# A change to a kernel

A Trainium2 kernel in Tile for eight cores. Each change is traced through the code before it is run; then its result is given, and at the end why.

## The inputs

From the reference program:

~~~python
D_MODEL = 1024
BATCH = 1
SEQ = 256
DEPTH = 2
EPS = 1e-6
ROPE_THETA = 10000.0
BLOCK = 128
MLA_HEADS = 4
MLA_Q_RANK = 256
MLA_KV_RANK = 128
MLA_NOPE = 128
MLA_ROPE = 64
MLA_V = 128
MLA_QK = MLA_NOPE + MLA_ROPE
MLA_WIDTH = MLA_HEADS * MLA_V
SWA_HEADS = 8
SWA_KV_HEADS = 2
SWA_HEAD_DIM = 64
WINDOW = 128
SWA_WIDTH = SWA_HEADS * SWA_HEAD_DIM
MIX_WIDTH = MLA_WIDTH + SWA_WIDTH
IN_SPLITS = (MLA_Q_RANK, MLA_KV_RANK, MLA_ROPE,
             SWA_HEADS * SWA_HEAD_DIM, SWA_KV_HEADS * SWA_HEAD_DIM, SWA_KV_HEADS * SWA_HEAD_DIM)
IN_COLS = sum(IN_SPLITS)
D_FF = 2816
kernel_name = "hybrid_mla_swa_sink_macaron"
_drawn_inputs = setup_float32
def setup_float32(seed: int = 0) -> dict:
    key = jax.random.key(0)
    ks = iter(jax.random.split(key, 32))
    def w(shape, fan_in):
        return jax.random.normal(next(ks), shape, jnp.float32) * (fan_in ** -0.5)
    def gain(shape):
        return 1.0 + 0.02 * jax.random.normal(next(ks), shape, jnp.float32)
    L = DEPTH
    return {
        "x": jax.random.normal(next(ks), (BATCH, SEQ, D_MODEL), jnp.float32),
        "ffn1_norm": gain((L, D_MODEL)),
        "ffn1_w_gate": w((L, D_MODEL, D_FF), D_MODEL),
        "ffn1_w_up": w((L, D_MODEL, D_FF), D_MODEL),
        "ffn1_w_down": w((L, D_FF, D_MODEL), D_FF),
        "mix_norm": gain((L, D_MODEL)),
        "w_in": w((L, D_MODEL, IN_COLS), D_MODEL),
        "mla_q_a_norm": gain((L, MLA_Q_RANK)),
        "mla_w_q_b": w((L, MLA_Q_RANK, MLA_HEADS * MLA_QK), MLA_Q_RANK),
        "mla_kv_a_norm": gain((L, MLA_KV_RANK)),
        "mla_w_kv_b": w((L, MLA_KV_RANK, MLA_HEADS * (MLA_NOPE + MLA_V)), MLA_KV_RANK),
        "mla_q_norm": gain((L, MLA_QK)),
        "mla_k_norm": gain((L, MLA_QK)),
        "swa_q_norm": gain((L, SWA_HEAD_DIM)),
        "swa_k_norm": gain((L, SWA_HEAD_DIM)),
        "swa_sinks": 0.5 * jax.random.normal(next(ks), (L, SWA_HEADS), jnp.float32),
        "mla_out_norm": gain((L, MLA_WIDTH)),
        "swa_out_norm": gain((L, SWA_WIDTH)),
        "w_o": w((L, MIX_WIDTH, D_MODEL), MIX_WIDTH),
        "ffn2_norm": gain((L, D_MODEL)),
        "ffn2_w_gate": w((L, D_MODEL, D_FF), D_MODEL),
        "ffn2_w_up": w((L, D_MODEL, D_FF), D_MODEL),
        "ffn2_w_down": w((L, D_FF, D_MODEL), D_FF),
    }
def setup_float32(seed=0):
    import zlib
    import numpy as np
    out = dict(_drawn_inputs(seed))
    spreads = {}
    factors = {'ffn1_norm': 4.358,
     'mla_q_a_norm': 6.119,
     'mla_kv_a_norm': 3.104,
     'mla_q_norm': 6.181,
     'mla_k_norm': 6.209,
     'swa_q_norm': 6.41,
     'swa_k_norm': 6.016,
     'swa_sinks': 30.481,
     'mla_out_norm': 11.49,
     'swa_out_norm': 11.419,
     'ffn2_norm': 7.879}
    for name, (base, spread) in spreads.items():
        noise = np.random.default_rng([zlib.crc32(name.encode()), seed]).standard_normal(out[name].shape)
        drawn = base * np.exp(spread * noise) if base else spread * noise
        out[name] = __import__('jax').numpy.asarray(drawn.astype(out[name].dtype))
    for name, factor in factors.items():
        out[name] = (out[name] * factor).astype(out[name].dtype)
    return out
def setup_inputs():
    return {k: jnp.asarray(v).astype(jnp.bfloat16) for k, v in setup_float32(0).items()}
~~~

## The kernel

This version passes the check below.

~~~python
import numpy as np
import ml_dtypes
from concourse import mybir
import concourse.bass as bass
BF = mybir.dt.bfloat16
F16 = mybir.dt.float16
F32 = mybir.dt.float32
ALU = mybir.AluOpType
ACTF = mybir.ActivationFunctionType
AXX = mybir.AxisListType.X
CORES = ("core_a", "core_b", "hbm")
EPS = 1e-6
FT = (128, 128, 96)
WARM = 0.55
LAT = None
def input_shard_spec():
    return {
        "ffn1_w_gate": (None, None, CORES),
        "ffn1_w_up": (None, None, CORES),
        "ffn1_w_down": (None, CORES, None),
        "ffn2_w_gate": (None, None, CORES),
        "ffn2_w_up": (None, None, CORES),
        "ffn2_w_down": (None, CORES, None),
        "mla_w_q_b": (None, None, ("core_a", "core_b")),
        "mla_w_kv_b": (None, None, ("core_a", "core_b")),
        "swa_sinks": (None, CORES),
    }
def _consts():
    p = np.arange(128)
    ident = np.eye(128, dtype=np.float32)
    neg = np.float32(-1e30)
    prev = np.where(p[None, :] > p[:, None], 0.0, neg)
    diag = np.where(p[None, :] <= p[:, None], 0.0, neg)
    fold = np.zeros((128, 128), np.float32)
    for i in range(64):
        for a in (i, i + 64):
            for b in (i, i + 64):
                fold[a, b] = 1.0
    blk = np.zeros((128, 128), np.float32)
    blk[:64, :64] = 1.0
    blk[64:, 64:] = 1.0
    cb = np.concatenate([ident, prev, diag, fold, blk], 1).astype(ml_dtypes.bfloat16)
    pos = np.arange(256, dtype=np.float32)
    inv = (1.0 / (np.float32(10000.0) ** (np.arange(0, 64, 2, dtype=np.float32) / 64))).astype(np.float32)
    ang = (pos[:, None] * inv[None, :]).astype(np.float32)
    cos, sin = np.cos(ang).T, np.sin(ang).T
    trig = np.concatenate([cos, cos, -sin, sin], 0).astype(np.float32)
    return cb, np.ascontiguousarray(trig)
def kernel(tc, ins, outs):
    nc = tc.nc
    out = outs[0]
    V, S, T, G = nc.vector, nc.scalar, nc.tensor, nc.gpsimd
    cb_np, trig_np = _consts()
    cb_d = nc.inline_tensor(cb_np, name="cst_bf")
    trig_d = nc.inline_tensor(trig_np, name="cst_trig")
    pid = nc.sync.partition_id()
    S.preload_act_table_set("natural_log_exp_and_others")
    with (
        tc.sbuf_pool(name="w", bufs=1) as wp,
        tc.sbuf_pool(name="wk", bufs=2) as wk,
        tc.psum_pool(name="pa", bufs=4) as pa,
        tc.psum_pool(name="ps", bufs=3) as ps,
        tc.psum_pool(name="pw", bufs=1) as pw,
    ):
        NR = 72
        rows = wp.tile([NR, 128], BF, name="rows")
        V.memset(rows[:], 0.0)
        xt = [wp.tile([128, 1024], BF, name=f"xt{b}") for b in range(2)]
        cb = wp.tile([128, 640], BF, name="cb")
        rows0 = wp.tile([8, 128], BF, name="rows0")
        nc.scalar.dma_start(out=rows0[:], in_=ins["ffn1_norm"][0].rearrange("(a p) -> a p", p=128))
        nc.sync.dma_start(out=xt[0][:], in_=ins["x"][0, 0:128, :])
        nc.sync.dma_start(out=cb[:, 0:128], in_=cb_d[:, 0:128])
        ident, maskp, foldm, blkm = cb[:, 0:128], cb[:, 128:384], cb[:, 384:512], cb[:, 512:640]
        rows2 = wp.tile([16, 128], BF, name="rows2")
        sk = wp.tile([1, 2], BF, name="sk")
        trig = wp.tile([128, 256], F32, name="trig")
        def load_rows():
            def ld(r, n, ap, c0=0, c1=128):
                nc.sync.dma_start(out=rows[r:r + n, c0:c1], in_=ap)
            ld(0, 16, ins["ffn1_norm"][:, :].rearrange("l (a p) -> (l a) p", p=128))
            ld(16, 16, ins["mix_norm"][:, :].rearrange("l (a p) -> (l a) p", p=128))
            ld(32, 16, ins["ffn2_norm"][:, :].rearrange("l (a p) -> (l a) p", p=128))
            ld(48, 4, ins["mla_q_a_norm"][:, :].rearrange("l (a p) -> (l a) p", p=128))
            ld(52, 2, ins["mla_kv_a_norm"][:, :])
            ld(54, 2, ins["mla_q_norm"][:, 0:128])
            ld(56, 2, ins["mla_k_norm"][:, 0:128])
            for r0, nm, o in ((64, "mla_q_norm", 128), (66, "mla_k_norm", 128), (68, "swa_q_norm", 0), (70, "swa_k_norm", 0)):
                ld(r0, 2, ins[nm][:, o:o + 64], 0, 64)
            V.tensor_copy(rows[64:72, 64:96], rows[64:72, 32:64])
            V.tensor_copy(rows[64:72, 96:128], rows[64:72, 0:32])
            nc.sync.dma_start(out=trig[:], in_=trig_d[:, :])
            nc.sync.dma_start(out=rows2[:, 0:64], in_=ins["mla_out_norm"][:, :].rearrange("l (a p) -> (l a) p", p=64))
            nc.sync.dma_start(out=rows2[:, 64:128], in_=ins["swa_out_norm"][:, :].rearrange("l (a p) -> (l a) p", p=64))
            nc.sync.dma_start(out=sk[:], in_=ins["swa_sinks"][:, :].rearrange("l o -> o l"))
        xo = wp.tile([32, 1024], BF, name="xo")
        WG, WU, WD = {}, {}, {}
        pending, posts = [], []
        def soon(fn, now):
            if now:
                fn()
            else:
                posts.append(fn)
        def run_posts():
            while posts:
                posts.pop(0)()
        def fetch(behind=None, us=2.6):
            while pending and us >= pending[0][0]:
                t, fn, _ = pending.pop(0)
                us -= t
                d = fn()
                if behind is not None:
                    tc.add_manual_dep(
                        d.ins, behind.ins.name,
                        mybir.DependencyInfo(mybir.DependencyClass.Sync, mybir.DependencyReason.DATA),
                        reason="weights queue behind the exchange")
        def need(key):
            while any(p[2] == key for p in pending):
                fetch(None, pending[0][0])
        def piece(key, us, out_, in_, post=None):
            def go():
                d = nc.sync.dma_start(out=out_, in_=in_)
                if post is not None:
                    soon(post, key[0] == 0)
                return d
            pending.append((us, go, key))
        def load_ffn(l, w, first=False):
            nm = f"ffn{w}"
            for D, k in ((WG, "gate"), (WU, "up")):
                t = wp.tile([128, 8, 384], BF, name=f"W{k}{l}{w}", tag=f"W{k}", bufs=2)
                soon(lambda t=t: G.memset(t[:, :, 352:384], 0.0), l == 0)
                src = ins[f"{nm}_w_{k}"][l].rearrange("(a p) f -> p a f", p=128)
                D[l, w] = t
                if first:
                    nc.sync.dma_start(out=t[:, :, 0:352], in_=src)
                    if k == "gate":
                        nc.sync.dma_start(out=xt[1][:], in_=ins["x"][0, 128:256, :])
                        nc.sync.dma_start(out=cb[:, 128:640], in_=cb_d[:, 128:640])
                else:
                    for a in (0, 4):
                        piece((l, w), 1.1, t[:, a:a + 4, 0:352], src[:, a:a + 4])
            t = wp.tile([128, 3, 1024], BF, name=f"Wd{l}{w}", tag="Wd", bufs=2)
            src = ins[f"{nm}_w_down"][l]
            if first:
                nc.sync.dma_start(out=t[:, 0:2, :], in_=src[0:256, :].rearrange("(a p) d -> p a d", p=128))
                nc.sync.dma_start(out=t[0:96, 2, :], in_=src[256:352, :])
            else:
                for a in range(3):
                    P = FT[a]
                    piece((l, w), 0.8, t[0:P, a, :], src[128 * a:128 * a + P, :])
            WD[l, w] = t
        WIN, WQB, WKV, WO = {}, {}, {}, {}
        def load_mix(l):
            q = wp.tile([128, 2, 256], BF, name=f"WQB{l}")
            kv = wp.tile([128, 192], BF, name=f"WKV{l}")
            WQB[l], WKV[l] = q, kv
            if l == 0:
                WQB[l] = wp.tile([128, 2, 256], F32, name="WQB32")
                WKV[l] = wp.tile([128, 192], F32, name="WKV32")
            def qpost():
                G.tensor_copy(q[:, :, 192:224], q[:, :, 160:192])
                G.tensor_copy(q[:, :, 224:256], q[:, :, 128:160])
                if l == 0:
                    G.tensor_copy(WQB[l][:], q[:])
            def kvpost():
                if l == 0:
                    G.tensor_copy(WKV[l][:], kv[:])
            w = wp.tile([128, 8, 832], BF, name=f"WIN{l}", tag="WIN")
            src = ins["w_in"][l].rearrange("(a p) f -> p a f", p=128)
            def swap(o):
                def go():
                    G.tensor_copy(w[:, :, o + 64:o + 96], w[:, :, o + 32:o + 64])
                    G.tensor_copy(w[:, :, o + 96:o + 128], w[:, :, o:o + 32])
                return go
            piece((l, 'm'), 0.73, w[:, :, 448:512], src[:, :, bass.ds(pid * 64 + 448, 64)], swap(448))
            piece((l, 'm'), 0.73, w[:, :, 576:640], src[:, :, bass.ds((pid // 4) * 64 + 960, 64)], swap(576))
            piece((l, 'm'), 0.73, w[:, :, 704:768], src[:, :, 384:448], swap(704))
            for a in (0, 4):
                piece((l, 'm'), 1.2, w[:, a:a + 4, 0:384], src[:, a:a + 4, 0:384])
            piece((l, 'm'), 0.73, w[:, :, 384:448], src[:, :, bass.ds((pid // 4) * 64 + 1088, 64)])
            piece((l, 'm'), 0.55, q[:, :, 0:192], ins["mla_w_q_b"][l].rearrange("(a p) f -> p a f", p=128), qpost)
            piece((l, 'm'), 0.18, kv[:, 0:128], ins["mla_w_kv_b"][l][:, 0:128])
            piece((l, 'm'), 0.09, kv[:, 128:192], ins["mla_w_kv_b"][l][:, bass.ds((pid % 2) * 64 + 128, 64)], kvpost)
            WIN[l] = w
            o = wp.tile([128, 8, 1024], BF, name=f"WO{l}", tag="WO")
            for r in (0, 4):
                for b in (0, 1):
                    piece((l, 'o'), 1.57, o[64 * b:64 * b + 64, r:r + 4], ins["w_o"][l][512 * b:512 * b + 512, :].rearrange("(r p) d -> p r d", p=64)[:, r:r + 4])
            WO[l] = o
        load_ffn(0, 1, True)
        for h in range(2):
            nc.sync.dma_start(out=xo[16 * h:16 * h + 16, :], in_=ins["x"][0, bass.ds(pid * 16 + 128 * h, 16), :])
        load_rows()
        load_mix(0)
        load_ffn(0, 2)
        fetch(None, 10.0)
        def const(nm, dt, val=None, src=None):
            t = wp.tile([128, 128], dt, name=nm)
            if src is None:
                V.memset(t[:], val)
            else:
                V.tensor_copy(t[:], src)
            return t[:]
        ones = const("ones", BF, 1.0)
        ones16 = const("ones16", F16, 1.0)
        halves16 = const("halves16", F16, 0.5)
        epst = wp.tile([128, 1], F32, name="epst")
        V.memset(epst[:], EPS)
        def rsq(o, i, scale=1.0, bias=None):
            if bias is None:
                S.activation(o, i, ACTF.Ln, scale=scale)
            else:
                S.activation(o, i, ACTF.Ln, scale=scale, bias=bias)
            S.activation(o, o, ACTF.Exp, scale=-0.5)
        SQ = 1.0 / 16
        SS = 256.0
        warm = pw.tile([128, 256], F32, name="warm")
        wsrc = wp.tile([128, 256], BF, name="wsrc")
        V.memset(wsrc[:], 1.0)
        def keep_warm(n):
            for _ in range(n):
                T.matmul(warm[:], ones, wsrc[:], start=True, stop=True)
        keep_warm(17)
        g0ps = ps.tile([128, 8], BF, name="g0ps", tag="s")
        T.transpose(g0ps[:], rows0[:], ident[0:8, 0:8])
        gc0 = wp.tile([128, 8], F32, name="gc0")
        V.tensor_copy(gc0[:], g0ps[:])
        def bc(ap, n):
            return ap.unsqueeze(2).to_broadcast([128, ap.shape[1], n])
        XT, R0 = {}, {}
        def prelude(b):
            tp = pa.tile([128, 8, 128], BF, name="tp", tag="a")
            for dt in range(8):
                T.transpose(tp[:, dt, :], xt[b][:, 128 * dt:128 * dt + 128], ident)
            X0 = wp.tile([128, 2, 8, 128], BF, name=f"XT{b}")
            xg0 = wk.tile([128, 8, 128], F32, name="xg0", tag="big", bufs=1)
            for c in (slice(0, 4), slice(4, 8)):
                V.tensor_tensor(xg0[:, c], tp[:, c], bc(gc0[:, c], 128), ALU.mult)
                S.activation(X0[:, 0, c], xg0[:, c], ACTF.Copy)
                V.tensor_tensor(X0[:, 1, c], xg0[:, c], X0[:, 0, c], ALU.subtract)
            sq = wk.tile([128, 8, 128], BF, name="sq0", tag="Y")
            S.activation(sq[:], tp[:], ACTF.Square)
            XT[b] = X0
            return sq
        def prelude_r(b, sq):
            mp = ps.tile([128, 128], F32, name="mp0", tag="s")
            for dt in range(8):
                T.matmul(mp[:], ones, sq[:, dt, :], start=(dt == 0), stop=(dt == 7))
            r0 = wp.tile([128, 128], F32, name=f"r0_{b}")
            rsq(r0[:], mp[:], 1.0 / 1024, epst[:])
            R0[b] = r0
        X = {}
        gc = wp.tile([128, NR], F32, name="gc")
        gout = wp.tile([128, 16], F32, name="gout")
        sink = wp.tile([128, 2], F32, name="sink")
        nsink = wp.tile([128, 2], F32, name="nsink")
        gqk = wp.tile([128, 2], F32, name="gqk")
        ident16 = wp.tile([128, 128], F16, name="ident16")[:]
        blk16 = wp.tile([128, 128], F16, name="blk16")[:]
        fold = {0: wp.tile([128, 128], F32, name="fold32")[:], 1: wp.tile([128, 128], F16, name="fold16")[:]}
        def prelude2():
            for t, c in ((ident16, ident), (blk16, blkm), (fold[0], foldm), (fold[1], foldm)):
                V.tensor_copy(t, c)
            gps = ps.tile([128, NR], BF, name="gps", tag="s")
            T.transpose(gps[:], rows[:], ident[0:NR, 0:NR])
            V.tensor_copy(gc[:], gps[:])
            xop = ps.tile([128, 8, 32], BF, name="xop", tag="s")
            for dt in range(8):
                T.transpose(xop[:, dt, :], xo[:, 128 * dt:128 * dt + 128], ident[0:32, 0:32])
            for h in range(2):
                X[h] = wp.tile([128, 8, 16], F32, name=f"X0_{h}")
                V.tensor_copy(X[h][:], xop[:, :, 16 * h:16 * h + 16])
            g2ps = ps.tile([128, 16], BF, name="g2ps", tag="s")
            T.transpose(g2ps[:], rows2[:], ident[0:16, 0:16])
            V.tensor_copy(gout[:], g2ps[:])
            skp = ps.tile([128, 2], F32, name="skp", tag="s")
            T.matmul(skp[:], ones[0:1, :], sk[:], start=True, stop=True)
            V.tensor_copy(sink[:], skp[:])
            V.tensor_scalar(nsink[:], sink[:], -1.0, None, ALU.mult)
            V.scalar_tensor_tensor(gqk[:], gc[:, 54:56], 192.0 ** -0.5, gc[:, 56:58], ALU.mult, ALU.mult)
        TR, TQ = {}, {}
        def tables(l, V, hs=(0, 1)):
            if l not in TR:
                TR[l] = wp.tile([128, 2, 3, 128], F32, name=f"TR{l}", tag="TR")
                TQ[l] = wp.tile([128, 2, 2, 128], F32, name=f"TQ{l}", tag="TQ")
            tr, tq = TR[l], TQ[l]
            for h in hs:
                tg = trig[:, 128 * h:128 * h + 128]
                V.tensor_scalar(tr[:, h, 0, :], tg, gc[:, 68 + l:69 + l], 0.125, ALU.mult, ALU.mult)
                V.tensor_scalar(tr[:, h, 1, :], tg, gc[:, 70 + l:71 + l], None, ALU.mult)
                V.tensor_scalar(tr[:, h, 2, :], tg, gc[:, 66 + l:67 + l], None, ALU.mult)
                V.tensor_copy(tq[:, h, 0, :], gqk[:, l:l + 1].to_broadcast([128, 128]))
                V.tensor_scalar(tq[:, h, 1, :], tg, gc[:, 64 + l:65 + l], 192.0 ** -0.5, ALU.mult, ALU.mult)
        stages = [(l, s) for l in range(2) for s in ("f1", "mx", "f2")]
        RS, AGX = {}, {}
        for (l, s) in stages:
            for h in range(2):
                k = (l, s, h)
                RS[k] = wp.tile([128, 8, 16 if s == "mx" else 128], F32 if (l, s) == (0, "f1") else F16, name=f"RS{l}{s}{h}")
                if (l, s) == stages[-1]:
                    AGX[k] = wp.tile([128, 1024], BF, name=f"AGX{l}{s}{h}")
                else:
                    AGX[k] = wp.tile([128, 8, 1, 8, 16], F16, name=f"AGX{l}{s}{h}")
        shared = [t[:] for d in (RS, AGX) for t in d.values()]
        with tc.collective(replica_groups=[list(range(8))], shared_outs=shared, sems=24) as cc:
            sems = iter(cc.sems)
            def a2a(dst, src):
                sem = next(sems)
                cc.remote_dma_broadcast_einops(dst, src, remote_sem=sem, rearrange="R p S f -> S p R f")
                cc.wait_inc(sem, 16, acquire=[dst])
            def ag(dst, src, pat="R p f -> S p R f"):
                sem = next(sems)
                cc.remote_dma_broadcast_einops(dst, src, remote_sem=sem, repeat=pat)
                cc.wait_inc(sem, 16, acquire=[dst])
            def ffn_up(l, w, h, xins, rB):
                if (l, w) != (0, 1):
                    need((l, w))
                bulk[h] = True
                g = pa.tile([128, 384], F32, name="g", tag="a")
                u = pa.tile([128, 384], F32, name="u", tag="a")
                nq = len(xins(0))
                def up(dst, W):
                    for t in range(3):
                        for dt in range(8):
                            xs = xins(dt)
                            for j, xx in enumerate(xs):
                                T.matmul(dst[:, 128 * t:128 * t + 128], W[:, dt, 128 * t:128 * t + 128], xx,
                                         start=(dt == 0 and j == 0), stop=(dt == 7 and j == len(xs) - 1))
                        if t < 2:
                            yield (0.53 * nq, 0.0)
                yield from up(g, WG[l, w])
                yield (0.53 * nq, 0.0)
                if rB is None and (l, w) == (0, 1):
                    prelude_r(h, SQ0[h])
                    rB = R0[h][:]
                r3 = None if rB is None else rB.unsqueeze(1).to_broadcast([128, 3, 128])
                def v3(t):
                    return t[:].rearrange("p (t n) -> p t n", t=3)
                gs = wk.tile([128, 384], F32, name="gs")
                th = wk.tile([128, 384], F32, name="th")
                if rB is not None:
                    V.tensor_tensor(v3(gs), v3(g), r3, ALU.mult)
                    S.activation(th[:], gs[:], ACTF.Exp, scale=-1.0)
                else:
                    S.activation(th[:], g[:], ACTF.Exp, scale=-1.0)
                    V.tensor_scalar(gs[:], g[:], 1.0 / 16, None, ALU.mult)
                V.tensor_scalar(th[:], th[:], 1e18, None, ALU.min)
                yield from up(u, WU[l, w])
                S.activation(th[:], th[:], ACTF.Ln, bias=1.0)
                S.activation(th[:], th[:], ACTF.Exp, scale=-1.0)
                bulk[h] = False
                yield (0.53 * nq, 0.2)
                V.tensor_tensor(gs[:], gs[:], u[:], ALU.mult)
                if rB is not None:
                    V.tensor_tensor(v3(gs), v3(gs), r3, ALU.mult)
                    V.tensor_tensor(gs[:], gs[:], th[:], ALU.mult)
                    a = [wk.tile([128, 384], BF, name=f"ahl{j}") for j in range(2)]
                    S.activation(a[0][:], gs[:], ACTF.Copy)
                    V.tensor_tensor(a[1][:], gs[:], a[0][:], ALU.subtract)
                    yield (0.0, 2.8)
                    return a
                a = wk.tile([128, 384], F16, name="a")
                V.tensor_tensor(a[:], gs[:], th[:], ALU.mult)
                yield (0.0, 1.4)
                return [a]
            def ffn_down(l, w, h, aa):
                first = (l, w) == (0, 1)
                Y = wk.tile([128, 8, 8, 16], F32 if first else F16, name="Y1" if first else "Y", tag="big" if first else "Y", bufs=1 if first else 2)
                for half in range(2):
                    for j in range(4):
                        if j % 2 == 0:
                            d = ps.tile([128, 2, 128], F32, name="d", tag="s")
                        dt = 4 * half + j
                        for t in range(3):
                            P = FT[t]
                            for q, a in enumerate(aa):
                                T.matmul(d[:, j % 2, :], WD[l, w][0:P, t, 128 * dt:128 * dt + 128], a[0:P, 128 * t:128 * t + 128],
                                         start=(t == 0 and q == 0), stop=(t == 2 and q == len(aa) - 1))
                        if j % 2:
                            yield (0.4 * len(aa), 0.0)
                            ov = Y[:, :, 4 * half + j - 1:4 * half + j + 1, :].rearrange("p s d j -> p d s j")
                            iv = d[:].rearrange("p d (s j) -> p d s j", j=16)
                            if j == 1 or first:
                                last = S.activation(ov, iv, ACTF.Copy)
                            else:
                                last = V.tensor_copy(ov, iv)
                a2a(RS[l, f"f{w}", h][:], Y[:].rearrange("p s d j -> p s (d j)"))
                fetch(last)
            def ffn_sum(l, w, h):
                r = RS[l, f"f{w}", h]
                if (l, w) == (0, 1):
                    p = wk.tile([128, 128], F32, name="psum1", bufs=1)
                    V.tensor_reduce(p[:], r[:].rearrange("p r f -> p f r"), AXX, ALU.add)
                    yield (0.0, 1.2)
                    return p
                p = ps.tile([128, 128], F32, name="sum", tag="s")
                for R in range(8):
                    T.matmul(p[:], ident16, r[:, R, :], start=(R == 0), stop=(R == 7))
                yield (0.53, 0.1)
                return p
            def resid(k, p, c, gcol):
                l, s, h = k
                pv = p[:].rearrange("p (d j) -> p d j", j=16)
                if gcol is None:
                    xs = wk.tile([128, 8, 16], BF, name="xs")
                    V.scalar_tensor_tensor(xs[:], pv, c, X[h][:], ALU.mult, ALU.add)
                    tp = pa.tile([16, 8, 128], BF, name="tpo", tag="a")
                    for dt in range(8):
                        T.transpose(tp[:, dt, :], xs[:, dt, :], ident)
                    ob = wk.tile([16, 8, 128], BF, name="ob", tag="Y")
                    S.activation(ob[:, 0:4, :], tp[:, 0:4, :], ACTF.Copy)
                    V.tensor_copy(ob[:, 4:8, :], tp[:, 4:8, :])
                    ag(AGX[k][:], ob[:].rearrange("p a n -> p (a n)"), "R j f -> S (R j) f")
                    nc.sync.dma_start(out=out[0, 128 * h:128 * h + 128, :], in_=AGX[k][:])
                    return
                xn = wk.tile([128, 8, 16], F32, name=f"xn{h}")
                V.scalar_tensor_tensor(xn[:], pv, c, X[h][:], ALU.mult, ALU.add)
                X[h] = xn
                sq = wk.tile([128, 8, 16], BF, name="sq")
                S.activation(sq[:], xn[:], ACTF.Square)
                xg = wk.tile([128, 8, 16], F32, name="xg")
                V.tensor_tensor(xg[:], xn[:], bc(gc[:, gcol:gcol + 8], 16), ALU.mult)
                yield (0.0, 1.0 if s == "mx" else 1.5)
                mp = ps.tile([128, 16], F32, name="mp", tag="s")
                for dt in range(8):
                    T.matmul(mp[:], ones, sq[:, dt, :], start=(dt == 0), stop=(dt == 7))
                yield (0.2, 0.1)
                r = wk.tile([128, 16], F32, name="r")
                rsq(r[:], mp[:], 1.0 / 1024, epst[:])
                rb = r[:].unsqueeze(1).to_broadcast([128, 8, 16])
                hs = wk.tile([128, 8, 16], F16, name="hs")
                last = V.tensor_tensor(hs[:], xg[:], rb, ALU.mult)
                ag(AGX[k][:].rearrange("p r q d j -> p r (q d j)"), hs[:].rearrange("p d j -> p (d j)"))
                fetch(last, 1.2 if (l, s) == (0, "f1") else 2.6)
            KN, KR, KS, VM, VS = {}, {}, {}, {}, {}
            for l in range(2):
                D = F32 if l == 0 else F16
                KN[l] = wp.tile([128, 256], D, name=f"KN{l}")
                KR[l] = wp.tile([128, 256], D, name=f"KR{l}")
                KS[l] = wp.tile([128, 256], D, name=f"KS{l}")
                for h in range(2):
                    VM[l, h] = wp.tile([128, 64], F16, name=f"VM{l}{h}")
                    VS[l, h] = wp.tile([128, 64], F16, name=f"VS{l}{h}")
            def mix_attn(l, h):
                D = F32 if l == 0 else F16
                sx = str(l)
                xg = AGX[l, "f1", h]
                nx = 1
                W = WIN[l]
                hs = slice(128 * h, 128 * h + 128)
                def proj(dst, o):
                    for dt in range(8):
                        for q in range(nx):
                            T.matmul(dst, W[:, dt, o:o + 128], xg[:, :, q, dt, :], start=(dt == 0 and q == 0), stop=(dt == 7 and q == nx - 1))
                c1 = 0.53 * nx
                need((l, "m"))
                bulk[h] = True
                a0 = pa.tile([128, 384], F32, name="a0", tag="a")
                a1 = pa.tile([128, 512], F32, name="a1p", tag="a")
                for i, o in ((2, 256), (0, 0), (1, 128)):
                    proj(a0[:, 128 * i:128 * i + 128], o)
                    yield (c1, 0.0)
                sqc = wk.tile([128, 384], F16, name="sqc")
                S.activation(sqc[:], a0[:], ACTF.Square, scale=SQ)
                cq = wk.tile([128, 2, 128], D, name="cq" + sx, tag="cq")
                V.tensor_scalar(cq[:, 0, :], a0[:, 0:128], gc[:, 48 + 2 * l:49 + 2 * l], None, ALU.mult)
                V.tensor_scalar(cq[:, 1, :], a0[:, 128:256], gc[:, 49 + 2 * l:50 + 2 * l], None, ALU.mult)
                proj(a1[:, 0:128], 448)
                yield (c1, 0.0)
                s2 = ps.tile([128, 256], F32, name="s2", tag="s")
                T.matmul(s2[:, 128:256], ones16, sqc[:, 256:384], start=True, stop=True)
                for i in range(2):
                    T.matmul(s2[:, 0:128], ones16, sqc[:, 128 * i:128 * i + 128], start=(i == 0), stop=(i == 1))
                ru = wk.tile([128, 128], F32, name="ru")
                rsq(ru[:], s2[:, 128:256], SS / 128, epst[:])
                tq = wk.tile([128, 128], F32, name="tq")
                V.tensor_scalar(tq[:], s2[:, 0:128], EPS / 256, EPS * EPS / SS, ALU.mult, ALU.add)
                proj(a1[:, 128:256], 576)
                yield (c1 + 0.2, 0.0)
                ckv = wk.tile([128, 128], D, name="ckv" + sx, tag="ckv")
                V.scalar_tensor_tensor(ckv[:], a0[:, 256:384], gc[:, 52 + l:53 + l], ru[:], ALU.mult, ALU.mult)
                b0 = pa.tile([128, 448], F32, name="b0", tag="a")
                for i in range(2):
                    for k in range(2):
                        T.matmul(b0[:, 128 * i:128 * i + 128], WQB[l][:, k, 128 * i:128 * i + 128], cq[:, k, :], start=(k == 0), stop=(k == 1))
                yield (0.3 if l else 1.05, 0.5)
                sq2 = wk.tile([128, 384], F16, name="sq2")
                S.activation(sq2[:, 0:256], b0[:, 0:256], ACTF.Square, scale=SQ)
                qt = wk.tile([128, 2, 128], F32, name="qt")
                V.tensor_tensor(qt[:].rearrange("p a n -> p (a n)"), b0[:, 0:256], TQ[l][:, h].rearrange("p a n -> p (a n)"), ALU.mult)
                proj(a1[:, 256:384], 704)
                T.matmul(b0[:, 256:384], WKV[l][:, 0:128], ckv[:], start=True, stop=True)
                T.matmul(b0[:, 384:448], ckv[:], WKV[l][:, 128:192], start=True, stop=True)
                yield (c1 + (0.15 if l else 0.5), 0.4)
                sqs = wk.tile([128, 384], F16, name="sqs")
                S.activation(sqs[:], a1[:, 0:384], ACTF.Square, scale=SQ)
                S.activation(sq2[:, 256:384], b0[:, 256:384], ACTF.Square, scale=SQ)
                rp = wk.tile([128, 384], D, name="rp" + sx, tag="rp")
                V.tensor_tensor(rp[:], a1[:, 0:384], TR[l][:, h].rearrange("p a n -> p (a n)"), ALU.mult)
                s3 = ps.tile([128, 512], F32, name="s3", tag="s")
                T.matmul(s3[:, 0:128], ones16, sq2[:, 0:128], start=True, stop=False)
                T.matmul(s3[:, 0:128], halves16, sq2[:, 128:256], start=False, stop=True)
                proj(a1[:, 384:512], 384)
                bulk[h] = False
                yield (c1 + 0.13, 0.2)
                rq_ = wk.tile([128, 128], F32, name="rq_")
                V.scalar_tensor_tensor(rq_[:], s3[:, 0:128], 1.0 / 192, tq[:], ALU.mult, ALU.add)
                T.matmul(s3[:, 256:512], halves16, sqs[:, 0:256], start=True, stop=True)
                T.matmul(s3[:, 128:256], ones16, sq2[:, 256:384], start=True, stop=False)
                T.matmul(s3[:, 128:256], halves16, sqs[:, 256:384], start=False, stop=True)
                fo = ps.tile([128, 256], F32, name="fo", tag="s")
                T.matmul(fo[:], fold[l], rp[:, 128:384], start=True, stop=True)
                rqk = wk.tile([128, 384], F32, name="rqk")
                rsq(rq_[:], rq_[:], SS)
                S.activation(rqk[:, 0:128], s3[:, 128:256], ACTF.Ln, scale=SS / 192, bias=epst[:])
                S.activation(rqk[:, 128:384], s3[:, 256:512], ACTF.Ln, scale=SS / 64, bias=epst[:])
                S.activation(rqk[:], rqk[:], ACTF.Exp, scale=-0.5)
                S.activation(VM[l, h][:], b0[:, 384:448], ACTF.Copy)
                vt = wk.tile([64, 128], F16, name="vt")
                V.tensor_copy(vt[:], a1[0:64, 384:512])
                qf = wk.tile([128, 2, 128], D, name="qf" + sx, tag="qf")
                V.tensor_tensor(qf[:], qt[:], rq_[:].unsqueeze(1).to_broadcast([128, 2, 128]), ALU.mult)
                V.tensor_tensor(KN[l][:, hs], b0[:, 256:384], rqk[:, 0:128], ALU.mult)
                V.tensor_tensor(KR[l][:, hs], fo[:, 128:256], rqk[:, 0:128], ALU.mult)
                qsw = wk.tile([128, 128], D, name="qsw" + sx, tag="qsw")
                G.tensor_tensor(qsw[:], rp[:, 0:128], rqk[:, 128:256], ALU.mult)
                V.tensor_tensor(KS[l][:, hs], fo[:, 0:128], rqk[:, 256:384], ALU.mult)
                yield (0.4 if l else 0.8, 2.6)
                nk = 128 * (h + 1)
                sc = pa.tile([128, 2, 256], F32, name="sc", tag="a")
                T.matmul(sc[:, 0, 0:nk], qf[:, 0, :], KN[l][:, 0:nk], start=True, stop=False)
                T.matmul(sc[:, 0, 0:nk], qf[:, 1, :], KR[l][:, 0:nk], start=False, stop=False)
                T.matmul(sc[:, 0, nk - 128:nk], ident, maskp[:, 128:256], start=False, stop=True)
                T.matmul(sc[:, 1, 0:nk], qsw[:], KS[l][:, 0:nk], start=True, stop=False)
                T.matmul(sc[:, 1, 0:nk], ident, maskp[:, 256 - nk:256], start=False, stop=True)
                vtp = ps.tile([128, 64], F16, name="vtp", tag="s")
                T.transpose(vtp[:], vt[:], ident16[0:64, 0:64])
                yield (0.35 * (h + 1) if l else 0.9 * (h + 1), 0.2)
                nm = wk.tile([128, 2], F32, name="nm")
                V.tensor_reduce(nm[:], sc[:, :, 0:nk], AXX, ALU.max, negate=True)
                V.tensor_tensor(nm[:, 1:2], nm[:, 1:2], nsink[:, l:l + 1], ALU.min)
                V.tensor_copy(VS[l, h][:], vtp[:])
                p = wk.tile([128, 2, 256], F16, name="p")
                sm = wk.tile([128, 3], F32, name="sm")
                S.activation(p[:, 0, 0:nk], sc[:, 0, 0:nk], ACTF.Exp, bias=nm[:, 0:1], accum_out=sm[:, 0:1])
                S.activation(p[:, 1, 0:nk], sc[:, 1, 0:nk], ACTF.Exp, bias=nm[:, 1:2], accum_out=sm[:, 1:2])
                S.activation(sm[:, 2:3], sink[:, l:l + 1], ACTF.Exp, bias=nm[:, 1:2])
                V.tensor_tensor(sm[:, 1:2], sm[:, 1:2], sm[:, 2:3], ALU.add)
                rs = wk.tile([128, 2], F32, name="rs")
                V.reciprocal(rs[:], sm[:, 0:2])
                for i in range(2):
                    V.tensor_scalar(p[:, i, 0:nk], p[:, i, 0:nk], rs[:, i:i + 1], None, ALU.mult)
                yield (0.0, 2.8)
                pt = ps.tile([128, 2, 2, 128], F16, name="pt", tag="s")
                for i in range(2):
                    for kb in range(h + 1):
                        T.transpose(pt[:, i, kb, :], p[:, i, 128 * kb:128 * kb + 128], ident16)
                pT = wk.tile([128, 2, 2, 128], F16, name="pT")
                S.activation(pT[:, 0, 0:h + 1], pt[:, 0, 0:h + 1], ACTF.Copy)
                V.tensor_copy(pT[:, 1, 0:h + 1], pt[:, 1, 0:h + 1])
                yield (0.27 * (h + 1), 0.85)
                av = ps.tile([128, 128], F32, name="av", tag="s")
                for i, VV in ((0, VM), (1, VS)):
                    for kb in range(h + 1):
                        T.matmul(av[64 * i:64 * i + 64, :], VV[l, kb][:], pT[:, i, kb, :], start=(kb == 0), stop=(kb == h))
                o = wk.tile([128, 8, 16], F16, name="o")
                last = S.activation(o[:].rearrange("p r j -> p (r j)"), av[:], ACTF.Copy)
                a2a(RS[l, "mx", h][:], o[:])
                fetch(last, 3.2)
                if l == 0:
                    run_posts()
                yield (0.27 * (h + 1), 3.0)
            def mix_out(l, h):
                need((l, "o"))
                r = RS[l, "mx", h]
                sq = wk.tile([128, 8, 16], F16, name="sqo")
                S.activation(sq[:], r[:], ACTF.Square, scale=SQ)
                og = wk.tile([128, 8, 16], F32, name="og", tag="xg")
                V.tensor_tensor(og[:], r[:], bc(gout[:, 8 * l:8 * l + 8], 16), ALU.mult)
                so = ps.tile([128, 16], F32, name="so", tag="s")
                for R in range(8):
                    T.matmul(so[:], blk16, sq[:, R, :], start=(R == 0), stop=(R == 7))
                ro = wk.tile([128, 16], F32, name="ro")
                rsq(ro[:], so[:], SS / 512, epst[:])
                yield (0.3, 0.87)
                mixed = wk.tile([128, 8, 16], F16, name="mixed")
                V.tensor_tensor(mixed[:], og[:], ro[:].unsqueeze(1).to_broadcast([128, 8, 16]), ALU.mult)
                po = ps.tile([128, 128], F32, name="po", tag="s")
                for dt in range(8):
                    for R in range(8):
                        T.matmul(po[:, 16 * dt:16 * dt + 16], WO[l][:, R, 128 * dt:128 * dt + 128], mixed[:, R, :], start=(R == 0), stop=(R == 7))
                    if dt == 3:
                        yield (1.0, 0.3)
                yield (1.0, 0.2)
                return po
            def ffn_in(l, w, h):
                if (l, w) == (0, 1):
                    return (lambda dt: [XT[h][:, 0, dt, :], XT[h][:, 1, dt, :]]), None
                t = AGX[(l, "mx", h) if w == 2 else (l - 1, "f2", h)]
                return (lambda dt: [t[:, :, 0, dt, :]]), None
            SQ0 = {}
            bulk = [False, False]
            downs = [0]
            def chain(h):
                SQ0[h] = prelude(h)
                yield (0.9, 2.0)
                for l in range(2):
                    xin, rB = ffn_in(l, 1, h)
                    a = yield from ffn_up(l, 1, h, xin, rB)
                    yield from ffn_down(l, 1, h, a)
                    downs[0] += 1
                    if downs[0] == 1:
                        prelude2()
                        tables(0, G)
                    elif downs[0] == 3:
                        run_posts()
                    if (l, h) == (0, 1):
                        load_ffn(1, 1)
                    yield (0.0, 4.6) if l == 0 else (0.0, 3.1)
                    p = yield from ffn_sum(l, 1, h)
                    yield from resid((l, "f1", h), p, 0.5 if l == 0 else 8.0, 16 + 8 * l)
                    yield (0.0, 4.0 if l == 0 else 3.2)
                    yield from mix_attn(l, h)
                    p = yield from mix_out(l, h)
                    yield from resid((l, "mx", h), p, 1.0, 32 + 8 * l)
                    if (l, h) == (0, 1):
                        load_mix(1)
                    yield (0.0, 3.3)
                    xin, rB = ffn_in(l, 2, h)
                    a = yield from ffn_up(l, 2, h, xin, rB)
                    if l == 0 and h == 1:
                        tables(1, V, (0,))
                    yield from ffn_down(l, 2, h, a)
                    if l == 0 and h == 1:
                        load_ffn(1, 2)
                        tables(1, V, (1,))
                    yield (0.0, 3.3)
                    p = yield from ffn_sum(l, 2, h)
                    yield from resid((l, "f2", h), p, 8.0, 8 if l == 0 else None)
                    yield (0.0, 3.3)
            gens, ready, pe = [chain(0), chain(1)], [0.0, 3.0], 0.0
            live, step = [True, True], [0, 0]
            E = mybir.EngineType
            with tc.manual_schedule(engines={E.PE, E.Pool}):
                while any(live):
                    h = min((i for i in range(2) if live[i]), key=lambda i: (max(ready[i], pe), bulk[i], i))
                    gap = ready[h] - pe
                    if gap > 0.4:
                        keep_warm(int(gap * WARM / 0.133))
                    try:
                        c = next(gens[h])
                    except StopIteration:
                        live[h] = False
                        continue
                    lat = LAT[h][step[h]] if LAT else c[1]
                    step[h] += 1
                    if c[0]:
                        pe = max(pe, ready[h]) + c[0]
                        ready[h] = pe + lat
                    else:
                        ready[h] += lat
~~~

## The check

Each version is built for the chip and then run in the instruction-level simulator with its race detector on. The run must end, and the outputs must be finite and agree with the reference within bounds. A version can fail by a data race, a semaphore race, a deadlock, NaN or inf, wrong values, a read of memory that it has not written, or a refusal by the build. The simulator fills memory that was never written with NaN and refuses most reads of bytes that still belong to an earlier tile. Tile gives a tile its slot at its first write; tiles of one tag take their slots in the order in which the code first writes them, while other ready work may be reordered; a deadlock over slots is found when the kernel is built.

## Change 1, to the kernel above

~~~diff
--- before.py
+++ after.py
@@ -619,7 +619,7 @@
                     yield (0.0, 4.6) if l == 0 else (0.0, 3.1)
                     p = yield from ffn_sum(l, 1, h)
                     yield from resid((l, "f1", h), p, 0.5 if l == 0 else 8.0, 16 + 8 * l)
-                    yield (0.0, 4.0 if l == 0 else 3.2)
+                    yield (0.0, 3.3)
                     yield from mix_attn(l, h)
                     p = yield from mix_out(l, h)
                     yield from resid((l, "mx", h), p, 1.0, 32 + 8 * l)
~~~

### Trace

1. The diff has one hunk: in `chain`, after the `f1` residual, `yield (0.0, 4.0 if l == 0 else 3.2)` becomes `yield (0.0, 3.3)`. No tile, bank, semaphore or shape changes. The value feeds `ready[h]`, so it alters the order in which the two generators emit code, including `fetch`, `run_posts` and `load_*`.

2. Is anything sensitive to that order? `piece` calls `soon(post, key[0] == 0)`, so a layer 1 post only enters `posts` when its piece is fetched. `run_posts()` occurs at the end of `mix_attn` for `l == 0` and when `downs[0] == 3`, and nowhere else. So every needed `(1,'m')` post must be fetched before the third f1 down ends (chain 0, l=1). The clock has to be worked out.

3. Up to the f1 residual both versions agree. Chain 0's four f1 downs end at pe 17.6; its `mp` step leaves ready0 = 25.42. Chain 1's downs end at 26.12, so ready1 = 30.72. The old value gives ready0 = 29.42, the new one 28.72.

4. Old order. Chain 0's `av` step is at 45.4, chain 1's at 55.6. Chain 1 ends its mx residual at 64.2, before chain 0's f2 down ends at 66.5. Chain 0's f2 residual ends at 72.6, chain 1's f2 down at 74.4. Chain 1's `ffn_sum` enters at 78.03 amid chain 0's bulk, and its f2 residual ends at 80.46. Chain 0's third down starts only at 81.22.

5. New order. Chain 0 runs `mix_attn` from 28.72; chain 1 finishes its f1 residual with ready 34.45, then 37.75. Chain 0's `av` is at 44.35 and chain 1's at 56.25. Chain 0 enters f2 at 57.12, its down ends at 63.8, and chain 1's mx residual with `load_mix(1)` comes at 66.3. Chain 0's f2 residual ends at 69.53 (ready 72.83). Chain 1's f2 down ends at 76.02 (ready 79.32). Chain 0's l=1 `ffn_up` ends near 77.8, ready 79.21, so its down starts before chain 1 is ready. Ties go to i=0, and the down ends at 80.81 with `run_posts`. Chain 1 has yet to do its f2 sum and residual.

6. Fetch budgets. `fetch(None, 10.0)` takes all `(0,'m')` (6.14) and two `o` pieces. Two `o` and seven `(0,2)` pieces remain. They go to the two f1 downs (one `o` each), chain 1's f1 residual (1.1), chain 0's mx (two 1.1), its residual (1.1, 0.8) and chain 1's mx (0.8, 0.8, and 1.1 of `(1,1)`). Chain 0's f2 down and chain 1's mx residual together leave two 0.8 pieces of `(1,1)` in either order.

7. The `(1,'m')` queue is 0.73 three times, 1.2, 1.2, 0.73, 0.55 (`qpost`), 0.18, 0.09. Chain 0's f2 residual takes 0.8, 0.8, 0.73. Chain 1's f2 down takes 0.73, 0.73 and stops with 1.14 below 1.2. In the old order chain 1's f2 residual takes 1.2, 1.2, then chain 0's third down takes 0.73, 0.55, 0.18, 0.09, so `qpost` is queued just before `run_posts`.

8. In the new order chain 0's third down takes only 1.2, 1.2, leaving 0.2. `run_posts` then does the three swaps without `qpost`. The `q` piece is fetched later, and its post is appended to a list that nothing drains.

9. Does anyone else write those bytes? For l=1 `WQB[1]` is `q`, its own tile `WQB1`. The DMA fills `q[:, :, 0:192]`; only `qpost` writes 192:256. `mix_attn(1, h)` uses `WQB[l][:, k, 128 * i:128 * i + 128]`, which for i=1 covers 128:256. Sixty-four columns are read unwritten. `kvpost` does nothing at l=1.

10. Other places. `load_ffn(1, 2)` and its memset posts come at 76.02, before 80.81. `tables(1, V, (0,))` precedes chain 0's use. Chain 0's layer 0 keys (36.2) precede chain 1's scores (49.5). For tag `a`, `b0` can wait on `a0`, whose last reader needs only matmuls already issued, which closes the slot cycle there.

11. Weighing: the missing `qpost` is fixed by the emission order, so it holds on every run. The ending gap of over a microsecond between 80.81 and chain 1's residual covers rounding. The forecast is a read of never-written columns of `WQB1`.

Verdict before the run: it reads memory that it has not written, or goes out of bounds (chance of passing: 6 in 100).

### Result

The version read memory that it had not written, or went out of bounds.

~~~text
concourse.bass_interp.WorkerFailure: Worker process crashed during simulation: 1 (exit code 1), 2 (exit code 1), 3 (exit code 1), 4 (exit code 1), 5 (exit code 1), 7 (exit code 1), 8 (exit code 1)
Worker 1 raised RuntimeError: Attempt to read data for sbuf tensor WQB1_1465 (id: 179) accessed memory that's partially uninitialized
(The other workers' errors are in this exception's `raised`, and on stderr.)
~~~

## Trying a fix

Steps 8 and 9 found it: the message's `WQB1` is layer 1's `q`, whose columns 192:256 only `qpost` writes. A repair that keeps the post deferred must drain `posts` after the last `(1, 'm')` fetch and before the first read, whatever the clock. Right behind `need((l, "m"))` does that.

~~~diff
--- before.py
+++ after.py
@@ -455,4 +455,6 @@
                 c1 = 0.53 * nx
                 need((l, "m"))
+                if l == 1:
+                    run_posts()
                 bulk[h] = True
                 a0 = pa.tile([128, 384], F32, name="a0", tag="a")
~~~

`need` issues every remaining layer 1 mix piece, so `qpost` is in `posts` when they drain, and both copies precede the `b0` matmuls. The copies now stand later in Pool's fixed order, but they wait only for a load whose predecessors and sends were emitted earlier, so no cycle appears. No tile is added. A race or value fault hidden behind the crash is the remaining risk, and it looks small. Chance of passing: 90 in 100.

The patched version passed the check.

The pass confirms that the drain behind `need((l, "m"))` cures the unwritten read and keeps the 3.3 delay; the patched version was not run on a chip. The fix's "after the last `(1, 'm')` fetch" asks too much: a drain after the `q` piece is issued suffices. The memset posts of `load_ffn(1, 1)` and `load_ffn(1, 2)` still rely on the clock; a `run_posts()` behind `need((l, w))` in `ffn_up` would cover them once the `load_ffn` call itself has been made.

## Why change 1 failed

The rule comes from the message and the code: bytes must be written before they are read, and a deferred post writes nothing until `run_posts` is called. Before the change only the emission order protected these lines: the 4.0 delay let chain 1's f2 residual make its `fetch` ahead of the third f1 down, so the drain found the post queued.

A chip would be harmed: the swapped rotary half of the q weights would be whatever SBUF held, giving wrong scores (not run).

The trace in hindsight. The deciding steps are 8 and 9, and they hold; the pass of the patched version, which adds only a drain before the first reader, agrees with them.

The clock values in steps 3 to 5 are hand sums and the message shows no emission times, but with `LAT = None` the order follows from the printed code alone.

To carry over. When a delay in a hand-made emission schedule changes, check that every deferred write is drained after its DMA is issued and before its first reader, whichever chain is emitted first.
